# A change to a kernel

A Trainium2 kernel in raw Bass. Each change is traced through the code before it is run; then its result is given, and at the end why.

## The inputs

From the reference program:

~~~python
D_MODEL = 1024
BATCH = 1
SEQ = 256
DEPTH = 2
RET_HEADS = 4
RET_QK_DIM = 128
RET_V_DIM = 256
RET_CHUNK = 128
SB_HEADS = 8
SB_HEAD_DIM = 128
SB_BLOCK = 128
D_FF = 4 * D_MODEL
ROPE_BASE = 10000.0
NORM_EPS = 1e-6
GN_EPS = 1e-5
RET_QK = RET_HEADS * RET_QK_DIM
RET_V = RET_HEADS * RET_V_DIM
SB_W = SB_HEADS * SB_HEAD_DIM
IN_SIZES = (RET_QK, RET_QK, RET_V, RET_V, SB_W, SB_W, SB_W, D_MODEL, D_MODEL)
D_IN = RET_QK * 2 + RET_V * 2 + SB_W * 3 + D_MODEL * 2
DEPTH_2 = 1
D_MIX = D_MODEL
POOL_WINDOWS = (2, 4, 8, 16)
POOL_GROUPS = len(POOL_WINDOWS)
POOL_CH = 64
POOL_WIDTH = POOL_GROUPS * POOL_CH
MAX_WIN = max(POOL_WINDOWS)
HGRN_WIDTH = D_MIX - POOL_WIDTH
HGRN_HEAD_DIM = 128
HGRN_HEADS = HGRN_WIDTH // HGRN_HEAD_DIM
CHUNK = 64
D_FF_2 = 4 * D_MODEL
RMS_EPS = 1e-5
IN_WIDTH = POOL_WIDTH + 4 * HGRN_WIDTH
_drawn_inputs = setup_inputs
def setup_inputs(seed=0):
    out = dict(first_inputs(seed))
    for name, value in second_inputs(seed + 1).items():
        if name != "x":
            out[name + "_2"] = value
    return out
def setup_inputs(seed=0):
    import zlib
    import numpy as np
    out = dict(_drawn_inputs(seed))
    spreads = {}
    factors = {'hgrn_norm_g_2': 2.67}
    for name, (base, spread) in spreads.items():
        noise = np.random.default_rng([zlib.crc32(name.encode()), seed]).standard_normal(out[name].shape)
        drawn = base * np.exp(spread * noise) if base else spread * noise
        out[name] = __import__('jax').numpy.asarray(drawn.astype(out[name].dtype))
    for name, factor in factors.items():
        out[name] = (out[name] * factor).astype(out[name].dtype)
    return out
~~~

## The kernel

This version passes the check below. Parts that the changes do not touch are left out, as marked.

~~~python
import math
from contextlib import ExitStack
import numpy as np
import concourse.bass as bass
from concourse import mybir
F32 = mybir.dt.float32
F32R = mybir.dt.float32r
U32 = mybir.dt.uint32
U8 = mybir.dt.uint8
ALU = mybir.AluOpType
ACT = mybir.ActivationFunctionType
X_AXIS = mybir.AxisListType.X
P = 128
D = 1024
T = 256
TILES = T // P
KT = D // P
DEPTH = 2
HALF = 512
RET_H, SB_H, HG_H = 4, 8, 6
# ... lines 21 to 31 left out
GATE_FLOOR = -40.0
NEVER = -1e9
NORM_EPS, RMS_EPS, GN_EPS = 1e-6, 1e-5, 1e-5
SLOTS = 4
# ... lines 36 to 38 left out
FF_PAIRS = MLP_PIECES // 2
MIX_USES, MLP_USES, MIX2_USES = 36, FF_PAIRS, 12
# ... lines 41 to 46 stand in the diff
        self.terms = tuple(t for t in terms if not isinstance(t[0], int))
    def __add__(self, n):
        return Place(self.fixed + n, *self.terms)
    def slot(self, n):
        assert all(stride % n == 0 for _, stride in self.terms)
        return self.fixed % n
    def count(self, more=0, per=1):
        v = self.fixed // per + more
        for reg, stride in self.terms:
            v = reg * (stride // per) + v
        return v
def constants():
# ... lines 59 to 71 left out
    before = (s < t).astype(f)
# ... lines 73 to 75 left out
    square = np.stack([np.eye(P, dtype=f), np.full((P, P), 1.0 / T, f), later, np.ones((P, P), f)], 1)
# ... lines 77 to 86 left out
def build(nc, x, w_in, p_ret, p_sb, w_out, w_up, w_down, g_mix, g_mlp, g_final, norm_mix_g_2, w_in_2, pool_w_2,
# ... lines 88 to 90 left out
    with ctx:
# ... lines 92 to 95 left out
        at = [0]
        def place(name, shape, dtype, offset=None):
            size = int(np.prod(shape[1:])) * mybir.dt.size(dtype)
            if offset is None:
                offset = at[0]
                at[0] += -(-size // 32) * 32
            assert base + offset + size <= slab_base(nc, 0), name
            return nc.alloc_sbuf_tensor_at(name, shape, dtype, offset=base + offset)
# ... lines 104 to 117 left out
        gain_row = place("gain_row", [P, D], F32, gain_row_at)
        ones_row = place("ones_row", [P, P], F32, gain_row_at + D * 4)
# ... lines 120 to 132 left out
        sq_r = place("sq_r", [P, 4, P], F32R, at[0])
        sq_c = place("sq_c", [P, 4, P], F32)
        ident, mean_w = (sq_c[:, i, :] for i in (0, 1))
        later, ones = sq_r[:, 2, :], sq_r[:, 3, :]
        rope_c = place("rope_c", [P, 2, T], F32)
# ... lines 138 to 143 stand in the diff
        mask_c = place("mask_c", [P, CAUSAL], F32)
        at[0] = -(-at[0] // ROW) * ROW
        sb_at = at[0]
# ... lines 147 to 149 left out
        ret_at = at[0]
        retqkv = place("retqkv", [P, RET_H, 4, T], F32)
        retT = place("retT", [P, RET_H * 2, 2 * T], F32R, ret_at)
        u_at = at[0]
# ... lines 154 to 158 left out
        logw_at = at[0]
        logw = place("logw", [P, 2, CAUSAL], F32)
        var_hi, var_lo = (place(f"var_{n}", [P, T], F32R, at[0] + i * T * 4) for i, n in enumerate(("hi", "lo")))
        wts = place("wts", [P, 2, CAUSAL], F32)
        rs = place("rs", [P, CAUSAL], F32)
        y_at = at[0]
        ry = place("ry", [P, 2, 2, T], F32)
        rest_hi = place("rest_hi", [P, 2, CAUSAL], F32R, at[0])
# ... lines 167 to 173 stand in the diff
        uT = place("uT", [P, 3, 2, 2 * T], F32R, u_at)
        us = place("us", [P, 2, T], F32, y_at)
        junk = place("junk", [P, 2, HALF], F32, y_at)
# ... lines 177 to 180 left out
        at[0] = mix_c_at
        hz = place("hz", [P, TILES, HG_H, P], F32)
        ho = place("ho", [P, HG_H, T], F32, mix_c_at)
        he_at = at[0]
        he = place("he", [P, TILES, HG_H, P], F32)
        hg = place("hg", [P, HG_H, T], F32, he_at)
        hk_at = at[0]
        hk = place("hk", [P, TILES, HG_H, P], F32)
        o_scale = place("o_scale", [P, HG_H, T], F32, hk_at)
        yT_at = at[0]
        k_ring = place("k_ring", [P, K_RING, TILES, HG_H, P], F32)
        yT = place("yT", [P, KT, 2 * T], F32R, yT_at)
# ... lines 193 to 195 left out
        k_cross = place("k_cross", [P, HG_H, P], F32)
        hq = place("hq", [P, TILES, HG_H, P], F32, htok_at + 2 * T * 4)
# ... lines 198 to 209 stand in the diff
        ps = ctx.enter_context(nc.psum_tensor("ps", [P, 8, HALF], F32))
        def sem(name):
            return ctx.enter_context(nc.semaphore(name))
        raw_in = [sem(f"raw_in{i}") for i in range(SLOTS)]
        hi_ready = sem("hi_ready")
        lo_ready = sem("lo_ready")
        piece_used = sem("piece_used")
        pair_act = sem("pair_act")
        pair_free = sem("pair_free")
        consts_in, decay_in, masks_in = sem("consts_in"), sem("decay_in"), sem("masks_in")
# ... lines 220 to 229 stand in the diff
        rstd_ready, root_log, wide_bias, wide_log, wide_root = (
            sem(n) for n in ("rstd_ready", "root_log", "wide_bias", "wide_log", "wide_root"))
# ... lines 232 to 252 left out
        consts2_in, cols_in, pads_zero, pool_w_zero, pool_w_in = (
            sem(n) for n in ("consts2_in", "cols_in", "pads_zero", "pool_w_zero", "pool_w_in"))
        lb_step, pool_step, pool_full, pool_hi = (
# ... lines 256 to 263 stand in the diff
            sem(n) for n in ("o_full", "o_copied", "o_squared", "o_mean", "o_log", "o_rstd", "o_normed", "o_gated",
                             "o_hi", "y_lo"))
# ... lines 266 to 310 left out
        def ring_piece(k):
            assert k != 1
            return Place(DEPTH * LAYER_PIECES + k - (k > 1))
# ... lines 314 to 320 left out
        DIAGS = HG_H // 2
# ... lines 322 to 364 left out
        def _(sp):
            def piece_in(piece, source):
                sp.wait_ge(piece_used, piece.count(1))
                s = piece.slot(SLOTS)
                d = raw[:, s, :].rearrange("p (k c) -> p k c", k=source.shape[1])
                sp.dma_start(d, source).then_inc(raw_in[s], 16)
            def gain_load(n, source, read=None):
                sp.wait_ge(*(read or (h_ready, n.count(1) * 4)))
                sp.dma_start(gain[:, n.slot(2), :], source.partition_broadcast(P)).then_inc(gain_in[n.slot(2)], 16)
# ... lines 374 to 393 left out
            def x_load(t):
                sp.dma_start(xs[:, t, :], xt[t]).then_inc(x_in[t], 16)
            def second_block_ahead():
# ... lines 397 to 405 stand in the diff
                    piece = Place(k, (L, LAYER_PIECES))
                    column = {"rq": 0, "rk": 512, "rv": 1024, "rg": 2048, "sbq": 3072, "sbk": 4096, "sbv": 5120,
                              "ga": 6144, "gb": 7168}.get(kind)
                    if kind in ("sbv", "rv"):
                        source = along(w_in[L], 4 * (i % 2), column + HALF * (i // 2))
                    elif column is not None:
                        source = across(w_in[L], column + 256 * i)
                    elif kind == "wout":
                        source = along(w_out[L], 4 * (i // 2), HALF * (i % 2))
                    else:
                        source = across({"pret": p_ret, "psb": p_sb}[kind][L], 256 * i)
                    if k == 0 and L == 0:
                        d = raw[:, 0, :].rearrange("p (k c) -> p k c", k=4)
                        sp.wait_ge(piece_used, 1)
                        sp.dma_start(d[:, 0:2, :], source[:, 0:2, :]).then_inc(first_half, 16)
                        sp.dma_start(d[:, 2:4, :], source[:, 2:4, :]).then_inc(raw_in[0], 16)
# ... lines 422 to 425 left out
                    if k == 3 and L == 0:
                        sp.dma_start(sq_c[:, 1:4, :], square[:, 1:4]).then_inc(masks_in, 16)
                        sp.dma_start(mask_c[:, :], mask).then_inc(masks_in, 16)
# ... lines 429 to 432 left out
                    if k == 10 and L == 0:
                        sp.dma_start(rope_c[:, :, :], rope).then_inc(consts_in, 16)
                    if k == 14 and L == 0:
                        sp.dma_start(decay_c[:, :, :], decay).then_inc(decay_in, 16)
                    if k == 12 and L == 1:
                        sp.dma_start(levels_c[:, :, :], levels).then_inc(cols_in, 16)
                        for row, part, n in ((LB_LOGIT, hgrn_lb_logits_2, HG_H), (HNORM, hgrn_norm_g_2, HG_H),
                                             (PSCALE, pool_scale_2, 2)):
                            sp.dma_start(hcol[:, row, 0:n], part[0].rearrange("(h p) -> p h", p=P),
                                         allow_slow_non_contiguous=True).then_inc(cols_in, 16)
                    if k == 16 and L == 1:
                        sp.wait_ge(pool_w_zero, 1)
                        for g in range(len(WINDOWS)):
                            lo = 64 * (g % 2)
                            sp.dma_start(pool_w[lo:lo + 64, g // 2, lo:lo + 64], pool_w_2[0, g]).then_inc(pool_w_in, 16)
# ... lines 448 to 478 left out
        def _(pe):
            def mm(o, lhsT, rhs, start, stop):
                return pe.matmul(o, lhsT, rhs, start=start, stop=stop)
# ... lines 482 to 539 left out
            def lo_products(piece, use):
# ... lines 541 to 550 left out
                last.then_inc(*((aside_used, 1) if piece is ASIDE else (piece_used, 1)))
# ... lines 552 to 568 left out
            def down(piece, i, first, slot):
# ... lines 570 to 572 left out
                last.then_inc(piece_used, 1)
            def mlp(n, stage, piece, use, then=None):
# ... lines 575 to 585 left out
                for t in range(TILES):
                    for j, slot in enumerate((1, 0, 2)):
# ... lines 588 to 596 left out
                        if t == 1:
                            last.then_inc(piece_used, 1)
            def out_products(piece, i, t, moving):
# ... lines 600 to 605 stand in the diff
            def out_piece(piece, i, moving=hT):
                for t in range(TILES):
                    last = out_products(piece, i, t, moving)
                last.then_inc(piece_used, 1)
            def out_by_token(n, piece, moving=hT):
                out_products(piece, 2, 0, moving).then_inc(out_full, 1)
                out_products(piece + 1, 3, 0, moving).then_inc(out_full, 1)
                turn_tile(n, 0, 0)
                out_products(piece, 2, 1, moving).then_inc(piece_used, 1)
                turn_tile(n, 0, 1)
                out_products(piece + 1, 3, 1, moving).then_inc(piece_used, 1)
# ... lines 617 to 629 stand in the diff
                if not L:
                    turn_tile(mixer_norm, 0, 0)
                    turn_tile(mixer_norm, 0, 1)
                    mm(ps[:, 1, 0:P], pool_w[:, 0, :], pool_w[:, 0, :], True, True)
                def stage(name, i):
                    pair, head = Place(i, (L, SB_H // 2)), Place(i, (L, RET_H))
                    if name == "sb_scores":
                        pe.wait_ge(pair_free, use_of("sbk", i, L).count(3))
# ... lines 638 to 652 left out
                    elif name == "sb_out":
                        pe.wait_ge(weight_exp, pair.count(1))
                        pe.wait_ge(pair_free, use_of("sbv", 2 * (i // 2), L).count(3))
# ... lines 656 to 667 left out
                    elif name == "ret_out":
# ... lines 669 to 671 left out
                        pe.wait_ge(pair_free, use_of("rv", 2 * (i // 2), L).count(3))
# ... lines 673 to 677 left out
                    elif name == "ret_var":
# ... lines 679 to 683 left out
                        mm(ps[:, 7, 0:T], mean_r, var_lo[:, :], False, True).then_inc(ret_var, 1)
# ... lines 685 to 756 left out
            def joined(piece, use, between):
# ... lines 758 to 768 left out
                last.then_inc(piece_used, 1)
            def pairs(kind, i):
# ... lines 771 to 779 left out
                elif kind == "level":
# ... lines 781 to 786 left out
                    pe.wait_ge(q_ready, DIAGS + i)
# ... lines 788 to 792 left out
                elif kind == "cross":
                    o = ps[:, pair_bank(CROSS):pair_bank(CROSS) + 2, :].rearrange("p b c -> p (b c)")
                    pe.wait_ge(placed_act, CROSS - MASKED - 1)
                    pe.wait_ge(q_ready, DIAGS + CROSS)
# ... lines 797 to 801 left out
            def slot(n):
                for kind, i in PAIR_SLOTS.get(n, ()):
                    if kind == "out":
                        pe.wait_ge(placed_act, CROSS - MASKED + 1)
                        for r in range(DIAGS):
                            for j in range(2):
                                h = 2 * r + j
                                o, c = ps[:, 4 + r, j * T:(j + 1) * T], slice(h * P, (h + 1) * P)
                                mm(o[:, 0:P], hv[:, 0, c], st[:, 0, h, :], True, True)
                                mm(o[:, P:T], hv[:, 0, c], cross[:, h, :], True, False)
                                last = mm(o[:, P:T], hv[:, 1, c], st[:, 1, h, :], False, True)
                            last.then_inc(o_full, 1)
                    elif kind == "mean":
                        pe.wait_ge(pool_step, 9)
                        pe.wait_ge(pool_w_in, 16 * len(WINDOWS))
                        for b in range(2):
                            last = mm(ps[:, 7, b * T:(b + 1) * T], pool_w[:, b, :], pmix[:, b, :], True, True)
# ... lines 819 to 826 stand in the diff
                kind, i = mixer2_piece(k)
                piece, use = k != 1 and ring_piece(k), Place(use0 + mixer2_use(k))
                if kind == "v":
                    hi, lo = split_ready(piece)
                    if i != 1:
                        pe.wait_ge(pair_free, use.count(1))
                    rows, width = (range(4 * i, 4 * i + 4), HALF) if i < 2 else (range(KT), 256)
                    for t in range(TILES):
                        if t == 1:
                            slot(2 * k)
                        for n, kk in enumerate(rows):
                            w = slice(n * width, (n + 1) * width)
                            last = three(ps[:, 2 * use.slot(2) + t, 0:width], hT[:, kk, :], t, hi[:, w], lo[:, w],
                                         kk == 0, kk == KT - 1)
# ... lines 841 to 850 stand in the diff
                slot(2 * k + 1)
            mlp(Place(5), ((1, DEPTH * FF_PAIRS),), ring_piece(MIX2_PIECES), Place(use0 + MIX2_USES))
        @block.scalar
        def _(act):
            def convert(piece):
                s = piece.slot(SLOTS)
                act.wait_ge(raw_in[s], piece.count(1, SLOTS) * 16)
                for half in HALVES:
                    act.activation(w_hi[:, s, half], raw[:, s, half], ACT.Copy).then_inc(hi_ready, 1)
            def carry_cross(piece, use):
                if piece is ASIDE:
                    act.wait_ge(aside_used, 1)
                else:
                    act.wait_ge(piece_used, piece.count(SLOTS + 1))
                b = 2 * use.slot(2)
                act.activation(carry[:, use.slot(2), :, :], ps[:, b:b + 2, T:2 * T], ACT.Copy).then_inc(pair_act, 1)
            def square_sum(n, m, t, c):
                act.wait_ge(x_ready, n.count(0) * 4 + (2 * t + c + 1))
# ... lines 869 to 871 left out
                act.activation(junk[:, c, :], xs[:, t, half], ACT.Square, scale=D ** -0.5,
                               accum_out=sumsq[:, 2 * t + c:2 * t + c + 1]).then_inc(sq_ready, 1)
            def inverse_root(n, t, bias):
                c = slice(t, t + 1)
                act.activation(rstd[:, c], sumsq[:, 2 * t + 1:2 * t + 2], ACT.Ln, bias=bias).then_inc(root_log, 1)
                act.wait_ge(root_log, 2 * n + t + 1)
                act.activation(rstd[:, c], rstd[:, c], ACT.Exp, scale=-0.5).then_inc(rstd_ready, 1)
            def norm_root(n, m, t):
                act.wait_ge(sq_ready, m.count(0) * 4 + 2 * (t + 1))
# ... lines 881 to 887 stand in the diff
                               accum_out=sumsq[:, 2 * t + 1:2 * t + 2]).then_inc(sq_ready, 2)
                act.wait_ge(sq_ready, 2 * (t + 1))
                inverse_root(0, t, norm_eps[:, 0:1])
            def turned_hi(h, t, c, step=1):
                act.wait_ge(h_turned, h.count(0) * 4 + (2 * t + c + 1))
                act.activation(hT[:, 4 * c:4 * c + 4, t * P:(t + 1) * P],
                               ps[:, token_bank(t, c), :].rearrange("p (k c) -> p k c", c=P)[:, :, ::step],
                               ACT.Copy).then_inc(h_hi, 1)
            def mlp(n, h, stage, piece, use, more, aside=False):
# ... lines 897 to 899 left out
                for t in range(TILES):
                    act.wait_ge(x_ready, n.count(1) * 4)
# ... lines 902 to 916 left out
                if aside:
                    act.wait_ge(aside_in, 16)
                    act.activation(aside_hi[:, HALVES[0]], aside_raw[:, HALVES[0]], ACT.Copy)
                    act.activation(aside_hi[:, HALVES[1]], aside_raw[:, HALVES[1]], ACT.Copy).then_inc(aside_hi_ready, 1)
                carry_cross(piece + 27, use + 14)
                convert(piece + 30)
                convert(piece + 31)
# ... lines 924 to 929 stand in the diff
                mixer_norm, here = Place(0, (L, 2)), Place(0, (L, LAYER_PIECES))
# ... lines 931 to 940 left out
                else:
                    first_root(0)
                    act.wait_ge(first_half, 16)
                    act.activation(w_hi[:, 0, HALVES[0]], raw[:, 0, HALVES[0]], ACT.Copy).then_inc(hi_ready, 1)
                    turned_hi(mixer_norm, 0, 0)
                    act.wait_ge(raw_in[0], 16)
                    act.activation(w_hi[:, 0, HALVES[1]], raw[:, 0, HALVES[1]], ACT.Copy).then_inc(hi_ready, 1)
# ... lines 948 to 953 left out
                def stage(name, i):
# ... lines 955 to 960 left out
                    elif name == "sb_rest":
                        act.wait_ge(neg_log_rest, pair.count(1))
                        act.activation(rest_hi[:, :, :], zs[:, :, :], ACT.Copy).then_inc(rest_rounded, 1)
# ... lines 964 to 966 left out
                    elif name == "sb_out":
                        act.wait_ge(sb_out, pair.count(1))
                        act.activation(sbT[:, 2 * i:2 * i + 2, 0:T],
                                       ps[:, 6, :].rearrange("p (j t) -> p j t", j=2), ACT.Copy).then_inc(sb_hi, 1)
                    elif name == "ret_out":
                        act.wait_ge(ret_out, head.count(1))
                        act.activation(rsq[:, :, :], ps[:, 5, :].rearrange("p (e t) -> p e t", e=2),
                                       ACT.Square).then_inc(ret_squared, 1)
                    elif name == "ret_var":
# ... lines 976 to 978 left out
                        act.activation(rrstd[:, :], rrstd[:, :], ACT.Exp, scale=-0.5).then_inc(ret_rstd, 1)
# ... lines 980 to 1028 left out
            def wide_inverse(t):
# ... lines 1030 to 1035 left out
                act.activation(v, v, ACT.Exp, scale=-0.5).then_inc(wide_root, 1)
# ... lines 1037 to 1054 left out
            for t in range(TILES):
                act.wait_ge(rstd_ready, 2 * 2 + (t + 1))
                act.activation(xs[:, t, :], wide[:, t, :], ACT.Copy, scale=rstd[:, t:t + 1]).then_inc(x_ready, 2)
            def taken(piece, use, o, width=T):
                act.wait_ge(piece_used, piece.count(SLOTS + 1))
                b = 2 * use.slot(2)
                act.activation(o, ps[:, b:b + 2, 0:width], ACT.Copy).then_inc(pair_act, 1)
            def taken_by_tile(piece, use, o):
                act.wait_ge(piece_used, piece.count(SLOTS + 1))
                b = 2 * use.slot(2)
                act.activation(o, ps[:, b:b + 2, 0:T].rearrange("p h (t c) -> p h t c", t=TILES),
                               ACT.Copy).then_inc(pair_act, 1)
            def taken_in_order(piece, use, o):
                act.wait_ge(piece_used, piece.count(SLOTS + 1))
                b = 2 * use.slot(2)
                act.activation(o[:, :, 0:P], ps[:, b:b + 2, 0:P], ACT.Copy)
                act.activation(o[:, :, P:T], ps[:, b:b + 2, P:T][:, :, ::-1], ACT.Copy).then_inc(pair_act, 1)
            def forget(i):
                z, e = hz[:, :, 2 * i:2 * i + 2, :], he[:, :, 2 * i:2 * i + 2, :]
                act.wait_ge(f_clamped, i + 1)
                act.activation(e, z, ACT.Exp, scale=-1.0).then_inc(f_exp, 1)
# ... lines 1076 to 1078 left out
                act.activation(z, z, ACT.Exp, scale=-1.0).then_inc(f_sig, 1)
            def forget_bound(i):
                act.wait_ge(f_k, 2 * (i + 1))
                for h in (2 * i, 2 * i + 1):
                    act.activation(hz[:, :, h, :], hz[:, :, h, :], ACT.Identity, scale=hcol[:, ONE_LESS, h:h + 1],
                                   bias=hcol[:, LB, h:h + 1]).then_inc(f_done, 1)
            def silu(n):
                act.wait_ge(silu_clamped, n + 1)
                act.activation(htmp[:, :, :], htmp[:, :, :], ACT.Exp, scale=-1.0).then_inc(silu_exp, 1)
                act.wait_ge(silu_exp, n + 1)
# ... lines 1089 to 1098 stand in the diff
                else:
                    act.wait_ge(k_even, n)
                    act.wait_ge(k_odd, n)
                if n >= K_RING and n < CROSS - 1:
                    act.wait_ge(pairs_full, DIAGS + n - K_RING + 1)
                m = LEVELS[n]
                if n == CROSS - 1:
                    act.activation(k_cross[:, :, m:P], k_level(n)[:, 1, :, m:P], ACT.Copy).then_inc(k_odd, 1)
# ... lines 1107 to 1110 left out
            def put(n):
                act.wait_ge(pairs_full, DIAGS + n)
                o = ps[:, pair_bank(n):pair_bank(n) + 2, :].rearrange("p b c -> p (b c)")[:, 0:HG_H * P]
                if n == CROSS:
                    act.activation(cross[:, :, :], o.rearrange("p (h c) -> p h c", c=P), ACT.Copy).then_inc(placed_act, 1)
                    return
                if n == MASKED:
                    act.wait_ge(placed_dve, DIAGS + MASKED - 1)
# ... lines 1119 to 1125 left out
            def scale_rows(r):
                act.wait_ge(o_mean, r + 1)
                v = o_scale[:, 2 * r:2 * r + 2, :]
                act.activation(v, ps[:, 4 + r, :].rearrange("p (h t) -> p h t", h=2), ACT.Ln, scale=T / P,
                               bias=rms_eps[:, 0:1]).then_inc(o_log, 1)
                act.wait_ge(o_log, r + 1)
                act.activation(v, v, ACT.Exp, scale=-0.5).then_inc(o_rstd, 1)
            def round_rows(r):
                act.wait_ge(o_gated, r + 1)
                act.activation(yT[:, 2 + 2 * r:4 + 2 * r, 0:T], o_square[:, 2 * r:2 * r + 2, :], ACT.Copy).then_inc(o_hi, 1)
            for k in range(MIX2_PIECES):
                kind, i = mixer2_piece(k)
                piece, use = ASIDE if k == 1 else ring_piece(k), Place(use0 + mixer2_use(k))
                h2 = slice(2 * i, 2 * i + 2)
# ... lines 1140 to 1145 left out
                    put(6)
                if k == 11:
# ... lines 1148 to 1154 stand in the diff
                    taken_by_tile(piece, use, by_head(hz, i))
                elif kind == "q":
                    taken_by_tile(piece, use, by_head(hq, i))
                elif kind == "pool":
                    taken_in_order(piece, use, pads[:, 0, :, PAD:])
# ... lines 1160 to 1167 stand in the diff
                    forget(i)
                    if i:
                        forget_bound(i - 1)
                    if i == 2:
                        forget_bound(2)
# ... lines 1173 to 1192 stand in the diff
                    carry_keys(3)
                if k == 8:
# ... lines 1195 to 1198 left out
            mlp(Place(6), Place(5), Place(2), ring_piece(MIX2_PIECES), Place(use0 + MIX2_USES), False)
# ... lines 1200 to 1205 left out
            act.activation(htok[:, 1, HALF:D], htok[:, 1, HALF:D], ACT.Copy, scale=rstd[:, 1:2]).then_inc(last_row, 1)
        @block.gpsimd
        def _(pool):
# ... lines 1209 to 1213 left out
            def mlp(stage, eps):
                for t in range(TILES):
                    c = slice(t, t + 1)
# ... lines 1217 to 1220 left out
            pool.memset(pool_w[:, :, :], 0.0).then_inc(pool_w_zero, 1)
            pool.memset(powers[:, 0:1], -0.5).then_inc(small_set, 1)
            pool.memset(powers[:, 1:2], -1.0).then_inc(small_set, 1)
            pool.memset(rms_eps[:, :], RMS_EPS).then_inc(small_set, 1)
# ... lines 1225 to 1231 stand in the diff
            pool.sem_inc(h_ready, 8)
            pool.sem_inc(gain_in[0], 16)
            pool.sem_inc(row_gained, 4)
            pool.sem_inc(mean_ready, 2)
            for L in range(DEPTH):
                if L:
                    means(Place(L), NORM_EPS)
                else:
                    for t in range(TILES):
                        pool.wait_ge(x_in[t], 16)
                        pool.sem_inc(x_ready, 2)
                for k in range(MIX_PIECES):
                    kind, i = mixer_piece(k)
                    if k == 20 and L == 1:
                        lbs = [hcol[:, r, :] for r in (LB_LOGIT, LB_EXP, LB, ONE_LESS)]
                        pool.wait_ge(cols_in, 64)
                        pool.tensor_tensor(lbs[1], lbs[0], lbs[0], ALU.subtract).then_inc(lb_step, 1)
                        pool.wait_ge(lb_step, 3)
                        pool.tensor_tensor(hcol[:, LB_P, :], lbs[1], hcol[:, LB_INV, :], ALU.mult).then_inc(lb_step, 1)
                        pool.wait_ge(lb_step, 4)
                        pool.tensor_tensor(lbs[2], hcol[:, LB_P, :], hcol[:, LB_P, :], ALU.subtract).then_inc(lb_step, 1)
# ... lines 1253 to 1295 left out
            pool.memset(pads[:, :, :, 0:PAD], 0.0).then_inc(pads_zero, 1)
            mlp(Place(2), norm_eps[:, 1:2])
# ... lines 1298 to 1303 stand in the diff
                    half = HALVES[n]
                    dve.wait_ge(hi_ready, piece.count(0) * 2 + (n + 1))
# ... lines 1306 to 1309 left out
            def split_lo(o, hi, value):
                return dve.tensor_tensor(o, value, hi.bitcast(F32), ALU.subtract)
            def add_cross(use, o):
                dve.wait_ge(pair_act, use.count(1))
                b = 2 * use.slot(2)
                dve.tensor_tensor(o, ps[:, b:b + 2, 0:T], carry[:, use.slot(2), :, :], ALU.add).then_inc(pair_free, 1)
            def quarter(t, c):
                return slice(c * HALF, (c + 1) * HALF)
            def gained(n, h, m, t, c):
                q = quarter(t, c)
                dve.wait_ge(x_ready, n.count(0) * 4 + (2 * t + c + 1))
# ... lines 1321 to 1332 left out
            def down_sum(n, h, stage, piece, t, c):
# ... lines 1334 to 1336 left out
                if (t, c) == (1, 1):
                    dve.wait_ge(piece_used, (piece + 31).count(SLOTS + 1))
                else:
                    dve.wait_ge(down_full, h.count(0, 2) * 3 + (2 * t + c + 1))
                dve.scalar_tensor_tensor(out=xs[:, t, q], in0=ps[:, 4 + 2 * t + c, :], scalar=row_scale[:, t:t + 1],
                                         in1=xs[:, t, q], op0=ALU.mult, op1=ALU.add).then_inc(x_ready, 1)
            def mlp(n, h, stage, piece, use, more, aside=False, late=False):
                def out_row(t, c):
# ... lines 1345 to 1347 left out
                    else:
                        dve.wait_ge(piece_used, (piece + (c - 2)).count(SLOTS + 1))
                    dve.tensor_tensor(xs[:, t, q], ps[:, 4 + 2 * t + c, :], xs[:, t, q], ALU.add).then_inc(x_ready, 1)
                    dve.wait_ge(x_ready, n.count(0) * 4 + (2 * t + c + 1))
# ... lines 1352 to 1637 left out
            def forget_in(i, use):
                z = hz[:, :, 2 * i:2 * i + 2, :]
                if i < 2:
                    dve.wait_ge(pair_act, use.count(1))
                    b = 2 * use.slot(2)
                    dve.tensor_tensor(by_head(hz, i), ps[:, b:b + 2, 0:T].rearrange("p h (t c) -> p h t c", t=TILES),
                                      carry[:, use.slot(2), :, :].rearrange("p h (t c) -> p h t c", t=TILES),
                                      ALU.add).then_inc(pair_free, 1)
                    dve.wait_ge(pair_free, use.count(3))
                else:
                    dve.wait_ge(pair_act, use.count(1))
                    dve.sem_inc(pair_free, 1)
                dve.tensor_scalar(z, z, GATE_FLOOR, None, ALU.max).then_inc(f_clamped, 1)
# ... lines 1651 to 1657 left out
            def span(n):
                if n == 1:
                    dve.wait_ge(f_done, HG_H)
# ... lines 1661 to 1665 left out
            def next_keys(n):
                if n == 0:
                    dve.wait_ge(f_k, HG_H)
                    dve.wait_ge(f_done, HG_H)
# ... lines 1670 to 1673 left out
                if n >= K_RING and n < CROSS - 1:
                    dve.wait_ge(pairs_full, DIAGS + n - K_RING + 1)
                m = LEVELS[n]
                if n == CROSS - 1:
                    dve.tensor_tensor(k_cross[:, :, 0:m], k_level(n)[:, 0, :, 0:m],
                                      spans[n][:, 0, :, 1:2].to_broadcast([P, HG_H, m]), ALU.mult).then_inc(k_even, 1)
# ... lines 1680 to 1683 left out
            def beside(v):
                t = htmp[:, :, :]
                return t if len(v.shape) == 3 else t.rearrange("p a (b c) -> p a b c", b=2)
            def silu_in(n, v, use):
                dve.wait_ge(pair_act, use.count(1))
                dve.sem_inc(pair_free, 1)
# ... lines 1690 to 1695 stand in the diff
                    dve.tensor_tensor(silu_queries(n), twos(hq, n), htmp[:, :, :].rearrange("p a (b two) -> p a b two", two=2),
                                      ALU.mult).then_inc(silu_done, 1)
                else:
                    dve.tensor_tensor(v, v, beside(v), ALU.mult).then_inc(silu_done, 1)
            def twos(tile, i):
                return strided(tile, 2 * i * P, (ROW_HEADS, TILES), (2, P), (1, 2))
            def silu_queries(i):
                return strided(hq3, 2 * i * TRIPLE, (HG_H * TRIPLE, TILES), (3, P), (1, 2))
            def third_of(i, row):
                return strided(hq3, 2 * i * TRIPLE + 2, (row, TILES), (3, P), (1, 1))
            def first_query(i):
                dve.wait_ge(silu_done, i + 1)
# ... lines 1708 to 1713 left out
            def next_query(n):
                dve.wait_ge(q_ready, DIAGS + n)
                if n:
                    dve.wait_ge(pairs_full, DIAGS + n)
# ... lines 1718 to 1726 left out
            def put_diagonal(r):
                dve.wait_ge(pairs_full, r + 1)
                if r == 0:
                    dve.wait_ge(cols_in, 64)
# ... lines 1731 to 1744 left out
            def put(n):
                m = LEVELS[n]
                dve.wait_ge(pairs_full, DIAGS + n)
                dve.wait_ge(placed_dve, DIAGS + n - 1)
# ... lines 1749 to 1775 left out
            def normed(r):
                v = ho[:, 2 * r:2 * r + 2, :]
                dve.wait_ge(o_rstd, r + 1)
                dve.wait_ge(o_copied, r + 1)
                dve.tensor_tensor(v, v, o_scale[:, 2 * r:2 * r + 2, :], ALU.mult).then_inc(o_normed, 1)
# ... lines 1781 to 1787 stand in the diff
                                  ALU.mult).then_inc(o_gated, 1)
            def gated_lo(r):
                v = o_square[:, 2 * r:2 * r + 2, :]
                dve.wait_ge(o_hi, r + 1)
                split_lo(yT[:, 2 + 2 * r:4 + 2 * r, T:2 * T], yT[:, 2 + 2 * r:4 + 2 * r, 0:T], v).then_inc(y_lo, 1)
            for k in range(MIX2_PIECES):
                kind, i = mixer2_piece(k)
                use = Place(use0 + mixer2_use(k))
                h2 = slice(2 * i, 2 * i + 2)
# ... lines 1797 to 1815 left out
                if k == 11:
                    for r in range(DIAGS):
# ... lines 1818 to 1827 stand in the diff
                if kind == "v":
                    next_query(2 * i + 1)
# ... lines 1830 to 1836 stand in the diff
                    keys(0)
                    keys(1)
# ... lines 1839 to 1842 left out
                if kind == "q":
                    silu_out(i, hq[:, :, h2, :])
# ... lines 1845 to 1856 left out
                    next_keys(4)
                if k == 9:
# ... lines 1859 to 1877 stand in the diff
                    gated(2)
                    gated_lo(2)
            dve.wait_ge(x_ready, 4 * 6)
            mlp(Place(6), Place(5), Place(2), ring_piece(MIX2_PIECES), Place(use0 + MIX2_USES), False, late=True)
            last_mlp = (Place(6), Place(5), Place(2), ring_piece(MIX2_PIECES))
# ... lines 1883 to 1903 left out
~~~

## The check

Each version is built for the chip and then run in the instruction-level simulator with its race detector on. The run must end, and the outputs must be finite and agree with the reference within bounds. A version can fail by a data race, a semaphore race, a deadlock, NaN or inf, wrong values, a read of memory that it has not written, or a refusal by the build. The simulator fills memory that was never written with NaN and refuses most reads of bytes that still belong to an earlier tile.

## Change 1, to the kernel above

~~~diff
--- before.py
+++ after.py
@@ -41,6 +41,7 @@
 LAYER_USES = MIX_USES + MLP_USES
 ALL_PIECES = DEPTH * LAYER_PIECES + MIX2_PIECES - 1 + MLP_PIECES
 ASIDE = "f1"
+ROW_AT = 96
 class Place:
     def __init__(self, fixed, *terms):
         self.fixed = fixed + sum(reg * stride for reg, stride in terms if isinstance(reg, int))
@@ -138,6 +139,7 @@
         levels_c = place("levels_c", [P, TILES, MASKS], F32)
         hcol = place("hcol", [P, 8, HG_H], F32)
         pool_w = place("pool_w", [P, 2, P], F32)
+        mean_r = place("mean_r", [P, P], F32R)[:, :]
         at[0] = -(-at[0] // ROW) * ROW
         mix_c_at = at[0]
         decay_c = place("decay_c", [P, RET_H, CAUSAL], F32)
@@ -167,7 +169,6 @@
         rest_lo = place("rest_lo", [P, 2, CAUSAL], F32R, htok_at)
         rsq = place("rsq", [P, 2, T], F32)
         rrstd = place("rrstd", [P, T], F32)
-        mean_r = place("mean_r", [P, P], F32R)[:, :]
         gtmp = (place("gtmp", [P, 2, T], F32), place("gtmp_odd", [P, 2, T], F32, logw_at))
         squares_at += 2 * 2 * T * 4
         squares = place("squares", [P, D], F32, squares_at)
@@ -198,12 +199,14 @@
         hq3_at = at[0]
         hq3 = place("hq3", [P, TILES, HG_H, TRIPLE], F32)
         o_square = place("o_square", [P, HG_H, T], F32, hq3_at)
+        o_sq_hi = place("o_sq_hi", [P, HG_H, T], F32R, at[0])
         qp = place("qp", [P, TILES, HG_H, P], F32)
         spans = [hz] + [place(f"span{m}", [P, TILES, HG_H, P // m], F32) for m in LEVELS[1:]]
         hv = place("hv", [P, TILES, HG_H * P], F32)
         st = place("st", [P, TILES, HG_H, P], F32)
         cross = place("cross", [P, HG_H, P], F32)
         htmp = place("htmp", [P, 2, T], F32)
+        o_sq_lo = place("o_sq_lo", [P, HG_H, T], F32R, at[0])
         pads = place("pads", [P, 5, 2, PAD + T], F32)
         pmix = place("pmix", [P, 2, T], F32, carry_at)
         LB_LOGIT, LB_EXP, LB, ONE_LESS, HNORM, PSCALE, LB_INV, LB_P = range(8)
@@ -220,10 +223,11 @@
         x_in = [sem("x_in0"), sem("x_in1")]
         ident_in, row_in, row_spread, first_half = (sem(n) for n in ("ident_in", "row_in", "row_spread", "first_half"))
         gain_in = [sem("gain_in0"), sem("gain_in1")]
-        small_set = sem("small_set")
+        small_set, row_zero = sem("small_set"), sem("row_zero")
         x_ready, row_gained = sem("x_ready"), sem("row_gained")
         sq_ready = sem("sq_ready")
         wide_ready, wide_sq_ready, wide_step = (sem(n) for n in ("wide_ready", "wide_sq_ready", "wide_step"))
+        o_split = sem("o_split")
         first_ready, diagonal_set = (sem(n) for n in ("first_ready", "diagonal_set"))
         first_turned, first_hi, first_lo = (sem(n) for n in ("first_turned", "first_hi", "first_lo"))
         mean_ready = sem("mean_ready")
@@ -256,8 +260,8 @@
             sem(n) for n in ("lb_step", "pool_step", "pool_full", "pool_hi"))
         f_clamped, f_exp, f_soft, f_sig, f_k, f_done, span_done = (
             sem(n) for n in ("f_clamped", "f_exp", "f_soft", "f_sig", "f_k", "f_done", "span_done"))
-        silu_clamped, silu_exp, silu_soft, silu_sig, silu_done, g_scaled = (
-            sem(n) for n in ("silu_clamped", "silu_exp", "silu_soft", "silu_sig", "silu_done", "g_scaled"))
+        silu_clamped, silu_exp, silu_soft, silu_sig, silu_done = (
+            sem(n) for n in ("silu_clamped", "silu_exp", "silu_soft", "silu_sig", "silu_done"))
         q_ready, k_even, k_odd, pairs_full, placed_dve, placed_act = (
             sem(n) for n in ("q_ready", "k_even", "k_odd", "pairs_full", "placed_dve", "placed_act"))
         o_full, o_copied, o_squared, o_mean, o_log, o_rstd, o_normed, o_gated, o_hi, y_lo = (
@@ -397,9 +401,7 @@
                 sp.dma_start(aside_raw[:, :].rearrange("p (k c) -> p k c", k=KT),
                              across(w_in_2[0], 1024 + 256)).then_inc(aside_in, 16)
                 gain_load(Place(5), norm_mix_g_2[0])
-            sp.dma_start(gain_row[0:1, :], g_mix[0:1, :]).then_inc(row_in, 16)
             x_load(0)
-            sp.dma_start(sq_c[:, 0, :], square[:, 0]).then_inc(ident_in, 16)
             for L in range(DEPTH):
                 for k in range(MIX_PIECES):
                     kind, i = mixer_piece(k)
@@ -600,6 +602,10 @@
                 hi, lo = split_ready(piece)
                 for k in range(4):
                     w = slice(k * HALF, (k + 1) * HALF)
+                    if moving is yT and t == 0 and i % 2 == 0 and k % 2 == 0:
+                        pe.wait_ge(y_lo, 2 + i + k // 2)
+                    if moving is yT and i < 2 and k == 0:
+                        pe.wait_ge(o_log, 1 + i if t == 0 else 3)
                     last = three(ps[:, 4 + 2 * t + i % 2, :], moving[:, 4 * (i // 2) + k, :], t, hi[:, w], lo[:, w],
                                  i < 2 and k == 0, i >= 2 and k == 3)
                 return last
@@ -617,13 +623,17 @@
             def causal(bank, lhs0, lhs1, rhs):
                 mm(bank[:, 0:T], lhs0, rhs, True, True)
                 return mm(bank[:, T:CAUSAL], lhs1, rhs[:, P:T], True, True)
+            def fill():
+                mm(ps[:, 1, 0:2 * P], pool_w[:, 0, :], pool_w[:, :, :].rearrange("p b c -> p (b c)"), True, True)
+            pe.wait_ge(pool_w_zero, 1)
+            fill()
             pe.wait_ge(small_set, 7)
+            pe.wait_ge(row_zero, 1)
             pe.wait_ge(row_in, 16)
             for c in range(2):
-                mm(ps[:, 2 + c, :], ones_row[0:1, :], gain_row[0:1, c * HALF:(c + 1) * HALF], True, True).then_inc(row_spread, 1)
-            pe.wait_ge(pool_w_zero, 1)
-            for n in (2 * P, P):
-                mm(ps[:, 1, 0:n], pool_w[:, 0, :], pool_w[:, :, :].rearrange("p b c -> p (b c)")[:, 0:n], True, True)
+                mm(ps[:, 2 + c, :], ones_row[0:ROW_AT + 1, :], gain_row[0:ROW_AT + 1, c * HALF:(c + 1) * HALF],
+                   True, True).then_inc(row_spread, 1)
+            fill()
             pe.wait_ge(ident_in, 16)
             for L in range(DEPTH):
                 mixer_norm = Place(0, (L, 2))
@@ -819,8 +829,9 @@
                         last.then_inc(pool_full, 1)
                         for r in range(DIAGS):
                             pe.wait_ge(o_copied, r + 1)
-                            pe.wait_ge(o_squared, r + 1)
-                            mm(ps[:, 4 + r, :], mean_w, o_square[:, 2 * r:2 * r + 2, :], True, True).then_inc(o_mean, 1)
+                            pe.wait_ge(o_split, r + 1)
+                            mm(ps[:, 4 + r, :], mean_r, o_sq_hi[:, 2 * r:2 * r + 2, :], True, False)
+                            mm(ps[:, 4 + r, :], mean_r, o_sq_lo[:, 2 * r:2 * r + 2, :], False, True).then_inc(o_mean, 1)
                     else:
                         pairs(kind, i)
             for k in range(MIX2_PIECES):
@@ -841,10 +852,8 @@
                     last.then_inc(piece_used, 1)
                 elif kind == "wout":
                     if i < 2:
-                        pe.wait_ge(y_lo, 3)
                         out_piece(piece, i, yT)
                     elif i == 2:
-                        pe.wait_ge(y_lo, 5)
                         out_by_token(Place(5), piece, yT)
                 elif k > 1:
                     joined(piece, use, lambda: slot(2 * k))
@@ -881,7 +890,7 @@
                 act.wait_ge(mean_ready, m.count(0) * 2 + (t + 1))
                 inverse_root(n, t, meansq[:, t:t + 1])
             def first_root(t):
-                act.wait_ge(x_ready, 2 * (t + 1))
+                act.wait_ge(x_in[t], 16)
                 if t:
                     act.wait_ge(sq_ready, 2)
                 act.activation(junk[:, :, :].rearrange("p a b -> p (a b)"), xs[:, t, :], ACT.Square, scale=D ** -0.5,
@@ -924,6 +933,8 @@
                 carry_cross(piece + 28, use + 15)
                 if more:
                     convert(piece + 32)
+            act.dma_start(gain_row[ROW_AT:ROW_AT + 1, :], g_mix[0:1, :]).then_inc(row_in, 16)
+            act.dma_start(sq_c[:, 0, :], square[:, 0]).then_inc(ident_in, 16)
             act.preload_act_table_set("natural_log_exp_and_others")
             act.wait_ge(small_set, 6)
             for L in range(DEPTH):
@@ -1089,10 +1100,6 @@
                 act.activation(htmp[:, :, :], htmp[:, :, :], ACT.Ln, bias=1.0).then_inc(silu_soft, 1)
                 act.wait_ge(silu_soft, n + 1)
                 act.activation(htmp[:, :, :], htmp[:, :, :], ACT.Exp, scale=-1.0).then_inc(silu_sig, 1)
-            def gate_scale(i):
-                act.wait_ge(silu_done, DIAGS + i + 1)
-                for h in (2 * i, 2 * i + 1):
-                    act.activation(hg[:, h, :], hg[:, h, :], ACT.Copy, scale=hcol[:, HNORM, h:h + 1]).then_inc(g_scaled, 1)
             def carry_keys(n):
                 if n == 0:
                     act.wait_ge(f_k, HG_H)
@@ -1148,7 +1155,8 @@
                     for r in range(DIAGS):
                         act.wait_ge(o_full, r + 1)
                         o = ps[:, 4 + r, :].rearrange("p (h t) -> p h t", h=2)
-                        act.activation(o_square[:, 2 * r:2 * r + 2, :], o, ACT.Square).then_inc(o_squared, 1)
+                        act.activation(o_square[:, 2 * r:2 * r + 2, :], o, ACT.Square)
+                        act.activation(o_sq_hi[:, 2 * r:2 * r + 2, :], o, ACT.Square).then_inc(o_squared, 1)
                 if k < 2:
                     carry_cross(piece, use)
                 elif kind == "f":
@@ -1160,8 +1168,10 @@
                 elif kind == "v" and i:
                     width = HALF if i == 1 else 256
                     taken(piece, use, hv[:, :, HALF * (i - 1):HALF * (i - 1) + width], width)
+                elif kind == "g" and i == 0:
+                    taken(piece, use, hg[:, h2, :])
                 elif kind == "g":
-                    taken(piece, use, hg[:, h2, :])
+                    act.sem_inc(pair_act, 1)
                 if k < MIX2_PIECES - 1 and k != 12:
                     convert(ring_piece(k + AHEAD))
                 if kind == "f":
@@ -1173,20 +1183,19 @@
                 if k == 10:
                     put(CROSS)
                 if k == 11:
+                    scale_rows(0)
                     act.wait_ge(pool_full, 1)
                     act.wait_ge(cols_in, 64)
                     for b in range(2):
                         act.activation(yT[:, b, 0:T], ps[:, 7, b * T:(b + 1) * T], ACT.Copy,
                                        scale=hcol[:, PSCALE, b:b + 1]).then_inc(pool_hi, 1)
-                    for r in range(DIAGS):
-                        scale_rows(r)
+                    scale_rows(1)
                     round_rows(0)
+                    scale_rows(2)
                 if kind in ("q", "g"):
                     silu(i + (DIAGS if kind == "g" else 0))
                     if k == 12:
                         convert(ring_piece(k + AHEAD))
-                    if kind == "g":
-                        gate_scale(i)
                 if kind == "q":
                     carry_keys(i)
                 if k == 7:
@@ -1225,7 +1234,7 @@
             pool.memset(gn_eps[:, :], GN_EPS).then_inc(small_set, 1)
             pool.memset(norm_eps[:, 0:1], NORM_EPS).then_inc(small_set, 1)
             pool.memset(norm_eps[:, 1:2], RMS_EPS).then_inc(small_set, 1)
-            pool.memset(ones_row[0:1, :], 1.0).then_inc(small_set, 1)
+            pool.memset(ones_row[:, :], 1.0).then_inc(small_set, 1)
             pool.wait_ge(small_set, 7)
             pool.sem_inc(piece_used, SLOTS)
             pool.sem_inc(pair_free, 2)
@@ -1298,6 +1307,7 @@
             means(Place(3), RMS_EPS)
         @block.vector
         def _(dve):
+            dve.memset(gain_row[0:ROW_AT, :], 0.0).then_inc(row_zero, 1)
             def convert(piece, halves=(0, 1)):
                 s = piece.slot(SLOTS)
                 for n in halves:
@@ -1690,6 +1700,27 @@
                 if n:
                     dve.wait_ge(silu_done, n)
                 dve.tensor_scalar(beside(v), v, GATE_FLOOR, None, ALU.max).then_inc(silu_clamped, 1)
+            def gate_pair(use):
+                return ps[:, 2 * use.slot(2):2 * use.slot(2) + 2, 0:T]
+            def gate_silu_in(i, use):
+                if i == 0:
+                    silu_in(DIAGS, hg[:, 0:2, :], use)
+                    return
+                dve.wait_ge(piece_used, ring_piece(10 + i).count(SLOTS + 1))
+                dve.wait_ge(silu_done, DIAGS + i)
+                dve.tensor_scalar(htmp[:, :, :], gate_pair(use), GATE_FLOOR, None, ALU.max).then_inc(silu_clamped, 1)
+            def gate_silu_out(i, use):
+                dve.wait_ge(silu_sig, DIAGS + i + 1)
+                dve.wait_ge(cols_in, 64)
+                for j in range(2):
+                    h = 2 * i + j
+                    last = dve.scalar_tensor_tensor(out=hg[:, h, :], in0=gate_pair(use)[:, j, :] if i else hg[:, h, :],
+                                                    scalar=hcol[:, HNORM, h:h + 1], in1=htmp[:, j, :],
+                                                    op0=ALU.mult, op1=ALU.mult)
+                last.then_inc(silu_done, 1)
+                if i:
+                    dve.wait_ge(silu_done, DIAGS + i + 1)
+                    dve.sem_inc(pair_free, 1)
             def silu_out(n, v):
                 dve.wait_ge(silu_sig, n + 1)
                 if n < DIAGS:
@@ -1781,7 +1812,7 @@
             def gated(r):
                 v, hs = ho[:, 2 * r:2 * r + 2, :], slice(2 * r, 2 * r + 2)
                 dve.wait_ge(o_normed, r + 1)
-                dve.wait_ge(g_scaled, 2 * (r + 1))
+                dve.wait_ge(silu_done, DIAGS + r + 1)
                 o = o_square[:, hs, :]
                 dve.tensor_tensor(o[:, :, 0:P], v[:, :, 0:P], hg[:, hs, 0:P], ALU.mult)
                 dve.tensor_tensor(o[:, :, P:T], v[:, :, P:T][:, :, ::-1], hg[:, hs, P:T][:, :, ::-1],
@@ -1818,10 +1849,14 @@
                         dve.wait_ge(o_squared, r + 1)
                         dve.tensor_copy(ho[:, 2 * r:2 * r + 2, :],
                                         ps[:, 4 + r, :].rearrange("p (h t) -> p h t", h=2)).then_inc(o_copied, 1)
+                        hs = slice(2 * r, 2 * r + 2)
+                        split_lo(o_sq_lo[:, hs, :], o_sq_hi[:, hs, :], o_square[:, hs, :]).then_inc(o_split, 1)
                 if kind == "f":
                     forget_in(i, use)
-                elif kind in ("q", "g"):
-                    silu_in(i + (DIAGS if kind == "g" else 0), hq[:, :, h2, :] if kind == "q" else hg[:, h2, :], use)
+                elif kind == "q":
+                    silu_in(i, hq[:, :, h2, :], use)
+                elif kind == "g":
+                    gate_silu_in(i, use)
                 elif kind == "pool" or kind == "v" and i:
                     dve.wait_ge(pair_act, use.count(1))
                     dve.sem_inc(pair_free, 1)
@@ -1830,7 +1865,7 @@
                 if k == 9:
                     next_keys(6)
                 if k == 12:
-                    silu_out(DIAGS + 2, hg[:, h2, :])
+                    gate_silu_out(2, use)
                 if k < MIX2_PIECES - 3:
                     convert(ring_piece(k + AHEAD))
                 if k == 1:
@@ -1859,19 +1894,19 @@
                     window(2)
                     window(3)
                 if kind == "g" and i == 0:
-                    silu_out(DIAGS, hg[:, h2, :])
+                    gate_silu_out(0, use)
                 if k == 11:
+                    normed(0)
+                    gated(0)
                     dve.wait_ge(pool_hi, 2)
                     for b in range(2):
                         dve.scalar_tensor_tensor(out=yT[:, b, T:2 * T], in0=ps[:, 7, b * T:(b + 1) * T],
                                                  scalar=hcol[:, PSCALE, b:b + 1], in1=yT[:, b, 0:T].bitcast(F32),
                                                  op0=ALU.mult, op1=ALU.subtract).then_inc(y_lo, 1)
-                    normed(0)
-                    gated(0)
+                    gated_lo(0)
                     normed(1)
                     normed(2)
-                    gated_lo(0)
-                    silu_out(DIAGS + 1, hg[:, h2, :])
+                    gate_silu_out(1, use)
                     gated(1)
                 if k == 12:
                     gated_lo(1)
~~~

### Trace

1. The hunks in order.
- `ROW_AT = 96`.
- `mean_r` (512 B per partition) moves into the constants ahead of `mix_c_at`.
- `o_sq_hi` is laid over `qp`, and `o_sq_lo` over `pads`.
- New semaphores are `row_zero` and `o_split`; `g_scaled` goes.
- The `gain_row` and `ident` DMAs move from SP to ACT, and the row lands on partition 96.
- `out_products` waits on `y_lo` and `o_log` per chunk.
- The row matmul takes 97 rows, with `fill()` before and after it.
- The mean matmul becomes two F32R products into banks 4 to 6.
- `first_root` waits on `x_in`.
- `gate_scale` is removed; `HNORM` is applied in `gate_silu_out`.
- Gates 1 and 2 are read straight from PSUM.
- At k = 11 the ACT and DVE work is reordered.

2. Row broadcast. PE reads `gain_row[0:97]` and `ones_row[0:97]`. Rows 0..95 come from `dve.memset(gain_row[0:ROW_AT, :], 0.0)` under `row_zero`, and row 96 from the ACT DMA under `row_in` 16. `ones_row[:, :]` is the last of the 7 `small_set` memsets. The sum is 96 zeros times one plus g times one, the same value as before. The memset and the DMA touch disjoint partitions. Could a tile that shares this address now collide? A full-height tile there already had to be ordered against partition 0, and PE reads every zeroed row before `row_spread`. Lines 104 to 117, which name the neighbours, are left out. No fault shows.

3. `fill()` waits on `pool_w_zero` and reads all of `pool_w`, 256 columns into bank 1. The second fill follows on PE, whose matmuls complete in program order. The pool weights are loaded much later (k = 16, L = 1). Closed.

4. `first_root(t)` reads `xs[:, t, :]` after `x_in[t]` 16, the full count that the Trainium skill's DMA page requires. The removed `x_ready` wait only relayed that count through Pool. `sq_ready` handling is unchanged. Closed.

5. `mean_r`. Its writer is in left-out lines. The name and dtype are unchanged, and retention still reads it. Its new home is disjoint from `retqkv`, `hz` and the rest, since `mix_c_at` is taken after it. Can the second mixer read it intact? Nothing printed is placed over it. Its 1/256 is a power of two, so F32R loses nothing, and `scale=T / P` doubles it to 1/128. The space total cannot be formed, and the growth ahead of the rounding to `ROW` is 512 B.

6. `o_sq_hi` over `qp`. Both are 2·6·128·4 = 6·256·4 = 6144 B. The last PE reader of `qp` is the cross product. `put(CROSS)` on ACT waits for it in `pairs_full`, then raises `placed_act`; the PE "out" slot waits `placed_act`, then raises `o_full`, on which ACT waits before writing `o_sq_hi`. Closed by `act.wait_ge(o_full, r + 1)`.

7. `o_sq_lo` over `pads`. It needs 6144 B; `pads` holds 10·(PAD+256)·4, at least 10240 B, so it stays inside. The windows run on DVE, and the writer of `o_sq_lo` is DVE as well. Is `window(3)` before k = 11? In the loop body it stands above the `g` branch with i == 0, under `if k == 9:`. The PE mean slot waits `pool_step` 9 before `o_mean`, and DVE's k = 11 `normed(0)` needs `o_mean`, so the windows must be issued before `normed(0)`. They stand in the body between the copy loop and this block. The next line printed after them is g with i == 0, which is k = 10, and the source reads as an earlier step.

8. Mean products. ACT writes `o_square` and then `o_sq_hi`; the second raises `o_squared`, and ACT is strict FIFO. DVE waits `o_squared`, copies bank 4+r to `ho`, writes `o_sq_lo` and raises `o_split`. PE waits `o_copied` and `o_split`; the latter carries the ACT reads transitively. The group is start=True, stop=False and then False, True, adjacent in one 512-column bank. hi + lo reconstructs the square. `gated` later overwrites `o_square`, which PE no longer reads; DVE's own read comes before the `o_split` that PE waits on ahead of `o_mean`, and `normed` waits for the `o_rstd` that follows `o_mean`. Closed.

9. Output waits. For i = 0, t = 0, k = 0, `y_lo` ≥ 2 covers yT 0 and 1; k = 2 waits 3, for yT 2 and 3. For i = 2, k = 0 waits 4 (yT 4, 5) and k = 2 waits 5 (yT 6, 7). DVE raises `y_lo` in that order: two pool blocks, then `gated_lo(0)`, (1), (2). Bank reuse: i = 0, t = 0 writes bank 4 with `o_log` ≥ 1; i = 1, t = 0 writes bank 5 with ≥ 2; t = 1 writes bank 6 with ≥ 3. Bank 7 at i = 1, t = 1 was last read by the pool blocks, and `y_lo` ≥ 2 has already passed. Closed.

10. Gate counts. Gates sit at k = 10, 11, 12 (`ring_piece(10 + i)`). For i = 0, `silu_in(3)` waits `silu_done` 3, and `gate_silu_out(0)` brings it to 4. For i = 1, `gate_silu_in` waits PE's `piece_used` for piece 11 and `silu_done` 4, then writes `htmp`; ACT's `silu(4)` gives `silu_sig` 5; the out step raises `silu_done` to 5. For i = 2 the value becomes 6. `gated(r)` waits 4 + r. The product is x·HNORM·sigmoid, the old value. Each instruction has one PSUM tensor input, one SBUF tensor and a [P, 1] scalar, which is legal on VectorE.

11. Can `act.sem_inc(pair_act, 1)` at k = 11 meet the wait meant for gate 0's copy? A sequencer increment may fire before earlier engine work completes. Between them ACT runs `silu(3)`, which waits `silu_clamped` 4, raised only after DVE passed that `pair_act` wait. At k = 12, `silu(4)` has come between. Closed.

12. Bank release. Use n on PE needs `pair_free` ≥ n+1, hence use n−2 freed. Gate 2 needs gate 0, released at k = 10. MLP uses need gates 1 and 2, released after `dve.wait_ge(silu_done, DIAGS + i + 1)`. `turn_tile` needs rows that DVE makes after its k = 12 work, whichever banks it touches. Closed, with `token_bank` unseen.

13. Deadlock at k = 11. DVE: copies and splits, gate 1 clamp, convert, `normed(0)`, `gated(0)`, pool lo, `gated_lo(0)`, `normed(1)`, `normed(2)`, gate 1 out, `gated(1)`. ACT: squares, convert, scale 0, pool hi, scale 1, round 0, scale 2, `silu(4)`. `o_rstd` 1 precedes `o_gated` 1, which precedes `o_hi` 1; scale 1 needs only PE's means, which need the copies and the splits, with `pool_step` 9 and the pool weights from before k = 11; scale 2 comes before `normed(2)`. `silu(4)` needs the clamp already issued. No cycle. ACT's earlier convert is held by `raw_in`, whose DMA waited for the slot's previous use.

14. Weighing. No fault is met. The riskiest new access is `o_sq_lo` over `pads`, closed by DVE's wait on `silu_sig` 4 at k = 10, which follows its last read of `pads`; next comes the direct gate read from PSUM, closed by `piece_used` and the late `pair_free`. The forecast is that the version passes.

Verdict before the run: it passes the check (chance of passing: 84 in 100).

### Result

The version passed the check. It also gave the right result on a Trainium2 chip.

## Why change 1 passed

A near version read memory that it had not written, or went out of bounds:

~~~text
RuntimeError: Attempt to read data for sbuf tensor mean_r_99 (id: 57) accessed memory that's potentially conflicting with
  - pads_138 (line 104, 
~~~

From that version to this one:

~~~diff
--- before.py
+++ after.py
@@ -140,4 +140,5 @@
         hcol = place("hcol", [P, 8, HG_H], F32)
         pool_w = place("pool_w", [P, 2, P], F32)
+        mean_r = place("mean_r", [P, P], F32R)[:, :]
         at[0] = -(-at[0] // ROW) * ROW
         mix_c_at = at[0]
@@ -169,5 +170,4 @@
         rsq = place("rsq", [P, 2, T], F32)
         rrstd = place("rrstd", [P, T], F32)
-        mean_r = place("mean_r", [P, P], F32R)[:, :]
         gtmp = (place("gtmp", [P, 2, T], F32), place("gtmp_odd", [P, 2, T], F32, logw_at))
         squares_at += 2 * 2 * T * 4
~~~

The change gives `mean_r` a second reader, late in the kernel: `mm(ps[:, 4 + r, :], mean_r, o_sq_hi[...], True, False)` in the "mean" slot of the second mixer. Its old place, after `rrstd`, lay in the retention scratch. The second mixer lays its own tiles over that region, because `at[0] = mix_c_at` starts the allocation again and `hz`, `he`, `hk`, the rings and `pads` follow. The line that keeps the read right is `mean_r = place("mean_r", [P, P], F32R)[:, :]` placed after `pool_w` and before `mix_c_at = at[0]`, so no tile allocated after that reset can start on it.

The near version differs only in that line's position. Its message says that a read of `mean_r_99` accessed memory potentially conflicting with `pads_138`: the weights for the mean shared bytes with `pads`, which the second mixer had written by then. The message does not name the reading instruction; it is likely the new mean product, since the retention reads come before `pads` is filled. The deciding rule is the simulator's refusal to read bytes that belong to another tile, taken from the message; the overlap itself follows from the order of the `place` calls.

The trace in hindsight. The forecast was right. Step 5 decided it: the new home lies ahead of `mix_c_at`. It says "Nothing printed is placed over it", which holds for the tiles allocated after the reset, but it did not say that the old home would have failed under the new late reader. Step 7 says "at least 10240 B": 10·(PAD+256)·4 with PAD at least 0 gives that, so the 6144 B of `o_sq_lo` fit. Steps 2, 5, 7 and 12 lean partly on left-out lines: the neighbours of `gain_row`, the writer of `mean_r`, the body of `window`, and `token_bank`. The pass settles in the simulator that the broadcast, the `pads` overlay and the bank releases raise no error; the chip's right result adds one run. One sentence of step 10 is too wide: "Each instruction has one PSUM tensor input, one SBUF tensor" holds for the products of gates 1 and 2, but for gate 0 `gate_silu_out` takes `hg[:, h, :]` as `in0`, so both of its tensor inputs lie in SBUF. That is legal too, and the verdict does not rest on it.

To carry over. When a change gives an existing tile a later reader, list every tile placed over its bytes between its write and that new read, including those allocated after an offset is reset to an earlier address.
